# A change to a kernel

A Trainium2 kernel in Tile for eight cores. Each change is traced through the code before it is run; then its result is given, and at the end why.

## The inputs

From the reference program:

~~~python
D_MODEL = 1024
BATCH = 1
SEQ = 1024
DEPTH = 1
FOX_HEADS = 8
FOX_DIM = 64
FOX_W = FOX_HEADS * FOX_DIM
DSA_HEADS = 8
DSA_DIM = 64
DSA_W = DSA_HEADS * DSA_DIM
IDX_HEADS = 8
IDX_DIM = 64
TOPK_MAX = 256
D_FF = 2816
QB = 128
ALPHA = (2.0 * DEPTH) ** 0.25
BETA = (8.0 * DEPTH) ** -0.25
LN_EPS = 1e-5
NEG_INF = -1e30
IDX_SCALE = (IDX_HEADS ** -0.5) * (IDX_DIM ** -0.5)
IN_WIDTHS = (FOX_W, FOX_W, FOX_W, FOX_HEADS,
             DSA_W, DSA_W, DSA_W, IDX_HEADS * IDX_DIM, IDX_DIM, IDX_HEADS,
             D_MODEL, D_MODEL)
IN_SCALES = (1.0, 1.0, BETA, 1.0,
             1.0, 1.0, BETA, 1.0, 1.0, 1.0,
             1.0, 1.0)
N_IN = sum(IN_WIDTHS)
kernel_name = "fox_dsa_gated_hybrid_deepnorm"
_drawn_inputs = setup_float32
def setup_float32(seed: int = 0) -> dict:
    key = jax.random.key(0)
    keys = jax.random.split(key, 32)
    f32 = jnp.float32
    def nrm(k, shape, fan_in, scale=1.0):
        return jax.random.normal(k, shape, f32) * (scale * fan_in ** -0.5)
    x = jax.random.normal(keys[0], (BATCH, SEQ, D_MODEL), f32)
    in_keys = jax.random.split(keys[1], len(IN_WIDTHS))
    w_in = jnp.concatenate(
        [nrm(kk, (DEPTH, D_MODEL, w), D_MODEL, s)
         for kk, w, s in zip(in_keys, IN_WIDTHS, IN_SCALES)], axis=-1)
    b_forget = jax.random.uniform(keys[2], (DEPTH, FOX_HEADS), f32, 1.0, 6.0)
    w_branch_a = nrm(keys[3], (DEPTH, FOX_W, D_MODEL), FOX_W)
    w_branch_b = nrm(keys[4], (DEPTH, DSA_W, D_MODEL), DSA_W)
    w_out = nrm(keys[5], (DEPTH, D_MODEL, D_MODEL), D_MODEL, BETA)
    ln1_g = 1.0 + 0.02 * jax.random.normal(keys[6], (DEPTH, D_MODEL), f32)
    ln1_b = 0.02 * jax.random.normal(keys[7], (DEPTH, D_MODEL), f32)
    w_ffn_in = nrm(keys[8], (DEPTH, D_MODEL, 2 * D_FF), D_MODEL, BETA)
    w_ffn_out = nrm(keys[9], (DEPTH, D_FF, D_MODEL), D_FF, BETA)
    ln2_g = 1.0 + 0.02 * jax.random.normal(keys[10], (DEPTH, D_MODEL), f32)
    ln2_b = 0.02 * jax.random.normal(keys[11], (DEPTH, D_MODEL), f32)
    return {"x": x, "w_in": w_in, "b_forget": b_forget,
            "w_branch_a": w_branch_a, "w_branch_b": w_branch_b, "w_out": w_out,
            "ln1_g": ln1_g, "ln1_b": ln1_b,
            "w_ffn_in": w_ffn_in, "w_ffn_out": w_ffn_out,
            "ln2_g": ln2_g, "ln2_b": ln2_b}
def setup_float32(seed=0):
    import zlib
    import numpy as np
    out = dict(_drawn_inputs(seed))
    spreads = {}
    factors = {'ln1_g': 2.732, 'ln1_b': 2.854, 'ln2_g': 2.926, 'ln2_b': 2.83}
    for name, (base, spread) in spreads.items():
        noise = np.random.default_rng([zlib.crc32(name.encode()), seed]).standard_normal(out[name].shape)
        drawn = base * np.exp(spread * noise) if base else spread * noise
        out[name] = __import__('jax').numpy.asarray(drawn.astype(out[name].dtype))
    for name, factor in factors.items():
        out[name] = (out[name] * factor).astype(out[name].dtype)
    return out
def setup_inputs():
    return {k: jnp.asarray(v).astype(jnp.bfloat16) for k, v in setup_float32(0).items()}
~~~

## The kernel

This version passes the check below. Lines that stand in the diff are not repeated here, as marked.

~~~python
import numpy as np
import ml_dtypes
import concourse.tile as tile
import concourse.bass as bass
from concourse import mybir
BF = mybir.dt.bfloat16
F32 = mybir.dt.float32
ACT = mybir.ActivationFunctionType
ALU = mybir.AluOpType
AX = mybir.AxisListType
NEG = -1e30
# ... lines 12 to 19 stand in the diff
O_IQ, O_IK, O_IW, O_GA = 3080, 3592, 3656, 3664
def input_shard_spec():
    return {}
def _tables():
    bf = ml_dtypes.bfloat16
    i = np.arange(128)
    ident = np.eye(128, dtype=np.float32)
    tri_q = np.where(i[None, :] > i[:, None], NEG, 0.0)
# ... lines 28 to 35 stand in the diff
    alibi = np.zeros((8, 2, 1024), np.float32)
    for c in range(8):
        q = 256 * (3 - p // 32) + 32 * c + p % 32
        causal[c] = np.where(k[None, :] > q[:, None], NEG, 0.0)
        slope = 2.0 ** -(c + 1.0)
        alibi[c, 0] = slope * (8 * (k // 8))
        alibi[c, 1] = slope * (k % 8)
    return cbf, cf, causal.astype(bf), alibi.astype(bf)
def kernel(tc, ins, outs):
    nc = tc.nc
    V, S, T, G = nc.vector, nc.scalar, nc.tensor, nc.gpsimd
    GROUP = [list(range(8))]
    cbf_d, cf_d, causal_d, alibi_d = [
        nc.inline_tensor(a, name=n) for a, n in zip(_tables(), ("cbf", "cf", "causal", "alibi"))
    ]
    x, w_in, out = ins["x"][0], ins["w_in"][0], outs[0][0]
    pid = nc.sync.partition_id()
    with (
        tc.tile_pool(name="big", bufs=1) as big,
        tc.tile_pool(name="misc", bufs=1) as misc,
        tc.tile_pool(name="two", bufs=2) as two,
        tc.tile_pool(name="pb", bufs=3, space=bass.MemoryType.PSUM) as pb,
        tc.tile_pool(name="psm", bufs=2, space=bass.MemoryType.PSUM) as psm,
# ... lines 59 to 121 stand in the diff
        for t in range(4, 8):
            w = 128 - 32 * (t // 2)
            G.memset(PT[:, t, :].rearrange("p (c q) -> p c q", c=8)[:, :, w:96], 0.0)
        Qd = misc.tile([66, 8, 128], BF, name="Qd")
        G.memset(Qd[64:66, :, :], 1.0)
        flip = [0]
        def evac(out, in_, scale=None):
            flip[0] ^= 1
            if flip[0]:
                if scale is None:
                    V.tensor_copy(out, in_)
                else:
                    V.tensor_scalar(out, in_, scale, None, ALU.mult)
            else:
                S.activation(out, in_, ACT.Copy, scale=1.0 if scale is None else scale)
        def transpose_rows(dst, src, n, scale=None):
            ps = psm.tile([128, n, 128], BF, name="tp", tag="s")
            for k in range(n):
# ... lines 140 to 177 stand in the diff
            else:
# ... lines 179 to 221 stand in the diff
            for t in range(nt):
# ... lines 223 to 229 stand in the diff
            inc = cc.remote_dma_broadcast_einops(Kd[0:66], dksrc[:], remote_sem=recv, repeat="R p f -> S p R f")
            inc += cc.remote_dma_broadcast_einops(
# ... lines 232 to 240 stand in the diff
        Lp = misc.tile([128, 8], F32, name="Lp")
        zero8 = misc.tile([128, 8], F32, name="zero8")
        bff = misc.tile([128, 1], F32, name="bff")
        V.memset(zero8[:], 0.0)
        V.tensor_copy(bff[:], bfor[:])
        V.tensor_scalar(z[:], fl[:], bff[:], None, ALU.add)
        S.activation(e[:], z[:], ACT.Abs)
        S.activation(e[:], e[:], ACT.Exp, scale=-1.0)
        S.activation(e[:], e[:], ACT.Ln, bias=1.0)
        V.scalar_tensor_tensor(L[:], z[:], 0.0, e[:], ALU.min, ALU.subtract)
        V.tensor_tensor_scan(Lp[:], L[:], zero8[:], 0.0, ALU.add, ALU.add)
        V.tensor_sub(Lp[:], Lp[:], L[:])
        ps = psm.tile([128, 8], F32, name="cps", tag="s")
        T.matmul(ps[:], triU, L[:], start=True, stop=False)
        T.matmul(ps[:], ones_f, Lp[:], start=False, stop=True)
        negc = misc.tile([128, 8], F32, name="negc")
        S.mul(negc[:], ps[:], -1.0)
        chl = misc.tile([128, 8, 2], BF, name="chl")
        V.tensor_copy(chl[:, :, 0], negc[:])
        V.tensor_sub(negc[:], negc[:], chl[:, :, 0])
        V.tensor_copy(chl[:, :, 1], negc[:])
        V.tensor_sub(negc[:], negc[:], chl[:, :, 1])
        ps = pb.tile([128, 1024], F32, name="ps", tag="b")
        for t in range(8):
            T.matmul(ps[64:66, t * 128:(t + 1) * 128], chl[:, t, :], ident, start=True, stop=True, tile_position=(0, 64))
        S.copy(Kf[64:66, :], ps[64:66, :])
        ps = psm.tile([128, 4, 128], F32, name="dqp", tag="s")
        for m in range(4):
            for k in range(8):
                T.matmul(ps[:, m, :], wdq[:, k, m * 128:(m + 1) * 128], xrT[:, k, :], start=k == 0, stop=k == 7)
        qdv = Qd[0:64].rearrange("p (m two) r -> p m two r", two=2)
        S.activation(qdv[:, :, 0, :], ps[0:64], ACT.Copy, scale=0.125)
        S.activation(qdv[:, :, 1, :], ps[64:128], ACT.Copy, scale=0.125)
        nm = misc.tile([128, 8], F32, name="nm")
        D = misc.tile([128, 8, 128], BF, name="D")
        for i in range(8):
            n = (i + 1) * 128
            ps = pb.tile([128, 1024], F32, name="ps", tag="b")
            for lo in range(0, n, 512):
                hi = min(n, lo + 512)
# ... lines 281 to 287 stand in the diff
            for n in range(2):
                for k in range(8):
                    c0 = br * 1024 + n * 512
                    T.matmul(ps[:, n * 512:(n + 1) * 512], xrT[:, k, :], wg[:, k, c0:c0 + 512], start=k == 0, stop=k == 7)
            S.activation(tg[br][:], ps[:], ACT.Tanh, scale=0.5)
        Df = D[:].rearrange("p a b -> p (a b)")
        for t in range(8):
            q0 = 256 * (t // 2)
            ps = pb.tile([128, 1024], F32, name="ps", tag="b")
            for lo, hi in ((q0, 512), (max(512, q0), 1024)):
                if lo >= hi:
                    continue
                T.matmul(ps[:, lo:hi], Kf[:, t * 128:(t + 1) * 128], Qf[:, lo:hi], start=True, stop=False)
                diag = lo <= t * 128 < hi
                T.matmul(ps[:, lo:hi], ones_bf, Df[:, lo:hi], start=False, stop=not diag)
                if diag and t % 2:
                    T.matmul(ps[:, q0:q0 + 256], ident, neg_tri_k, start=False, stop=True)
                elif diag:
                    T.matmul(ps[:, q0:q0 + 128], ident, tri_k, start=False, stop=True)
            nj = 4 - t // 2
            S.activation(PT[:, t].rearrange("p (c g r) -> p g c r", c=8, g=4)[:, 0:nj][:, ::-1],
                         ps[:, q0:].rearrange("p (j c r) -> p j c r", j=nj, c=8), ACT.Exp, bias=negc[:, t:t + 1])
        def normalize(dst, ps, r):
            pv = ps[:].rearrange("p (b f) -> p b f", b=2)[:, :, 0:260].rearrange("p b (c d) -> p b c d", d=65)
            V.reciprocal(r[:].rearrange("p (b c) -> p b c", b=2), pv[:, :, :, 64])
            for b in range(2):
                V.tensor_tensor(dst[:, 4 * b:4 * b + 4, :], pv[:, b, :, 0:64],
                                r[:, 4 * b:4 * b + 4].unsqueeze(2).to_broadcast([128, 4, 64]), ALU.mult)
        oasrc = misc.tile([128, 8, 64], BF, name="oasrc")
        oarcv = misc.tile([128, 8, 64], BF, name="oarcv")
        ps = pb.tile([128, 1024], F32, name="ps", tag="b")
        for c in range(8):
            o0 = (c // 4) * 512 + (c % 4) * 65
            for t in PV_ORDER:
                w = 128 if t < 2 else 96
                T.matmul(ps[0:w, o0:o0 + 65], PT[:, t, c * 128:c * 128 + w], Vf[:, t, :], start=t == 0, stop=t == 1)
        ra = misc.tile([128, 8], F32, name="ra")
        normalize(oasrc, ps, ra)
        with tc.collective(replica_groups=GROUP, shared_outs=[oarcv[:]], sems=1) as cc:
# ... lines 327 to 337 stand in the diff
        mt = [big.tile([128, 512], F32, name=f"mt{i}", offset=B + 8192 + 2048 * i) for i in range(2)]
        def branch(oT, w, n):
            ps = psm.tile([128, 512], F32, name="bp", tag="s")
            for k in range(4):
                T.matmul(ps[:], oT[:, k, :], w[:, k, n * 512:(n + 1) * 512], start=k == 0, stop=k == 3)
            return ps
        transpose_rows(oaT[:], oarcv[:].rearrange("p h d -> p (h d)"), 4)
        for n in range(2):
            ps = branch(oaT, wa, n)
            V.scalar_tensor_tensor(mg[n][:], tg[0][:, n * 512:(n + 1) * 512], 1.0, ps[:], ALU.add, ALU.mult)
        segs, off = [], 0
        for t in range(8):
            w = 128 - 32 * (t // 2)
            if t == 4:
                off = 0
            segs.append((off, w))
            off += w
        mx = misc.tile([128, 8], F32, name="mx")
        Phs = [big.tile([128, 832], BF, name=f"Ph{i}", offset=B + 4096 + 1664 * i) for i in range(2)]
# ... lines 357 to 362 stand in the diff
                T.matmul(ps[:, n * 512:(n + 1) * 512], Qd[:, h, :], Kd[0:66, h, n * 512:(n + 1) * 512], start=True, stop=True)
# ... lines 364 to 372 stand in the diff
            for half in range(2):
                ps = psm.tile([128, 512], F32, name="stp", tag="s")
                for t in range(4 * half, 4 * half + 4):
                    o, w = segs[t]
                    T.matmul(ps[:, o:o + w], Kd[0:66, h, t * 128:(t + 1) * 128], Qd[:, h, 0:w], start=True, stop=False)
                    T.matmul(ps[:, o:o + w], Lh[:, t * 128:(t + 1) * 128], ident[:, 0:w], start=False, stop=True)
                if half == 0:
                    S.activation(Ph[:, 0:448], ps[:, 0:448], ACT.Exp)
                else:
                    for u in range(2):
                        w = 64 - 32 * u
                        S.activation(Ph[:, 448 + 192 * u:640 + 192 * u].rearrange("p (t w) -> p t w", t=2)[:, :, 0:w],
                                     ps[:, 128 * u:128 * u + 2 * w].rearrange("p (t w) -> p t w", t=2), ACT.Exp)
            o0 = (h // 4) * 512 + (h % 4) * 65
            for t in PV_ORDER:
                w = 128 if t < 2 else 96
                o = 128 * t if t < 2 else 96 * t + 64
                T.matmul(pso[0:w, o0:o0 + 65], Ph[:, o:o + w], Vd[:, h, t, :], start=t == 0, stop=t == 1)
# ... lines 391 to 398 stand in the diff
        for n in range(2):
            sl = slice(n * 512, (n + 1) * 512)
            ps = branch(obT, wb, n)
            V.scalar_tensor_tensor(mt[n][:], tg[1][:, sl], 1.0, ps[:], ALU.add, ALU.mult)
            V.tensor_add(merged[:, sl], mg[n][:], mt[n][:])
            transpose_rows(mT[:, 4 * n:4 * n + 4, :], merged[:, sl], 4, 0.5)
        def layer_stats(zt, tagn):
            st = misc.tile([128, 2, 6], F32, name=f"st{tagn}")
            mv = misc.tile([128, 2], F32, name=f"mv{tagn}")
            rs = misc.tile([128, 1], F32, name=f"rs{tagn}")
            for n in range(2):
                V.bn_stats(st[:, n, :], zt[:, n * 512:(n + 1) * 512])
            V.bn_aggr(mv[:], st[:].rearrange("p a b -> p (a b)"))
            V.tensor_scalar(rs[:], mv[:, 1:2], LN_EPS, None, ALU.add)
            G.tensor_tensor(rs[:], rs[:], mhalf[:], ALU.pow)
            return mv, rs
        mhalf = misc.tile([128, 1], F32, name="mhalf")
        G.memset(mhalf[:], -0.5)
# ... lines 417 to 429 stand in the diff
        ps = pb.tile([128, 1024], F32, name="ps", tag="b")
        for n in range(2):
            sl = slice(n * 512, (n + 1) * 512)
            for k in range(8):
                T.matmul(ps[:, sl], mT[:, k, :], wo[:, k, sl], start=k == 0, stop=k == 7)
        for n in range(2):
            sl = slice(n * 512, (n + 1) * 512)
            V.scalar_tensor_tensor(z1[:, sl], xr[:, sl], ALPHA, ps[:, sl], ALU.mult, ALU.add)
        mv, rs = layer_stats(z1, "1")
        y1 = misc.tile([128, 1024], BF, name="y1", tag="my")
        V.tensor_scalar(y1[:], z1[:], mv[:, 0:1], rs[:], ALU.subtract, ALU.mult)
        x1T = big.tile([128, 8, 128], BF, name="x1T", offset=C)
        x1a = big.tile([128, 1024], F32, name="x1a", offset=C + 2048)
        hT = big.tile([128, 22, 128], BF, name="hT", offset=C + 6144)
        every = [big.tile([128, 8, 512], BF, name=f"every{i}", offset=C + 12288 + 8192 * i) for i in range(2)]
        ps = psm.tile([128, 8, 128], BF, name="tp", tag="s")
        for k in range(8):
            T.transpose(ps[:, k, :], y1[:, k * 128:(k + 1) * 128], ident)
        for k in range(8):
            if k % 2:
                V.tensor_scalar(x1T[:, k, :], ps[:, k, :], g1c[:, k:k + 1], b1c[:, k:k + 1], ALU.mult, ALU.add)
# ... lines 451 to 467 stand in the diff
            V.tensor_tensor(hb[:, 0:w], sg[:, 0:w], ps[:, 512:512 + w], ALU.mult)
# ... lines 469 to 476 stand in the diff
        for n in range(2):
            sl = slice(n * 512, (n + 1) * 512)
            V.scalar_tensor_tensor(z2[:, sl], x1a[:, sl], ALPHA, psy[:, sl], ALU.mult, ALU.add)
        mv, rs = layer_stats(z2, "2")
        yo = misc.tile([128, 1024], BF, name="yo", tag="mo")
        ov = out.rearrange("(j c r) d -> j r c d", j=4, c=8)
        for n in range(2):
            sl = slice(n * 512, (n + 1) * 512)
            V.scalar_tensor_tensor(z2[:, sl], z2[:, sl], mv[:, 0:1], lnr[2][:, sl], ALU.subtract, ALU.mult)
            V.scalar_tensor_tensor(yo[:, sl], z2[:, sl], rs[:], lnr[3][:, sl], ALU.mult, ALU.add)
        with tc.collective(replica_groups=GROUP, shared_outs=[e[:] for e in every], sems=2) as cc:
            incs = [cc.remote_dma_broadcast_einops(every[n][:], yo[:, n * 512:(n + 1) * 512], remote_sem=cc.sems[n], repeat="R p f -> S p R f") for n in range(2)]
            for n in range(2):
                cc.wait_inc(cc.sems[n], incs[n], acquire=[every[n][:]])
        for n in range(2):
            for g in range(4):
                (nc.sync if g % 2 else nc.scalar).dma_start(out=ov[3 - g, :, :, n * 512:(n + 1) * 512], in_=every[n][32 * g:32 * g + 32])
~~~

## The check

Each version is built for the chip and then run in the instruction-level simulator with its race detector on. The run must end, and the outputs must be finite and agree with the reference within bounds. A version can fail by a data race, a semaphore race, a deadlock, NaN or inf, wrong values, a read of memory that it has not written, or a refusal by the build. The simulator fills memory that was never written with NaN and refuses most reads of bytes that still belong to an earlier tile. Tile gives a tile its slot at its first write; tiles of one tag take their slots in the order in which the code first writes them, while other ready work may be reordered; a deadlock over slots is found when the kernel is built.

## Change 1, to the kernel above

~~~diff
--- before.py
+++ after.py
@@ -12,8 +12,7 @@
 BIG = 2.0 ** 99
 ALPHA = 2.0 ** 0.25
 LN_EPS = 1e-5
-NBIS = 14
-TOPK = 256.0
+NTRI = 9
 PV_ORDER = (0, 2, 3, 4, 5, 6, 7, 1)
 O_FQ, O_FK, O_FV, O_FL = 0, 512, 1024, 1536
 O_DQ, O_DK, O_DV = 1544, 2056, 2568
@@ -28,8 +27,8 @@
     tri_k = np.where(i[:, None] > i[None, :], NEG, 0.0)
     ones = np.ones((128, 128))
     cbf = np.concatenate([ident, tri_q, np.full((128, 128), NEG), tri_k, ones], axis=1).astype(bf)
-    pow2 = np.broadcast_to(0.5 ** (np.arange(NBIS) + 1), (128, NBIS))
-    cf = np.concatenate([(i[:, None] <= i[None, :]).astype(np.float32), ones, pow2], axis=1).astype(np.float32)
+    pow3 = np.broadcast_to(3.0 ** np.arange(NTRI + 1), (128, NTRI + 1))
+    cf = np.concatenate([(i[:, None] <= i[None, :]).astype(np.float32), ones, pow3], axis=1).astype(np.float32)
     k = np.arange(1024)
     p = np.arange(128)
     causal = np.zeros((8, 128, 1024), np.float32)
@@ -59,63 +58,55 @@
     ):
         A, B, C = 0, 90112, 135168
         xs = big.tile([128, 8, 1024], BF, name="xs", offset=A)
+        wA = big.tile([128, 8, 128], BF, name="wA", offset=A + 16384)
+        wB = big.tile([128, 8, 128], BF, name="wB", offset=A + 18432)
+        wv = big.tile([128, 8, 129], BF, name="wv", offset=A + 20480)
         w_idx = big.tile([128, 8, 584], BF, name="w_idx", offset=A + 22656)
-        wqk = big.tile([128, 8, 128], BF, name="wqk", offset=A + 16384)
-        wki = big.tile([128, 8, 128], BF, name="wki", offset=A + 18432)
-        wv = big.tile([128, 8, 129], BF, name="wv", offset=A + 20480)
         wdq = big.tile([128, 8, 512], BF, name="wdq", offset=A + 32000)
         wg = big.tile([128, 8, 2048], BF, name="wg", offset=A + 40192)
         PT = big.tile([128, 8, 1024], BF, name="PT", offset=A + 72960)
         xT = big.tile([128, 8, 1024], BF, name="xT", offset=B)
         Kd = big.tile([128, 8, 1024], BF, name="Kd", offset=B + 16384)
         Vd = big.tile([128, 8, 8, 65], BF, name="Vd", offset=B + 32768)
-        wa = big.tile([128, 4, 1024], BF, name="wa", offset=C)
-        wb = big.tile([128, 4, 1024], BF, name="wb", offset=C + 8192)
+        score = big.tile([128, 1024], F32, name="score", offset=C)
+        scr = big.tile([128, 1024], F32, name="scr", offset=C + 4096)
+        Ac = big.tile([128, 1024], BF, name="Ac", offset=C + 8192)
+        Nb = big.tile([128, 1024], BF, name="Nb", offset=C + 10240)
+        cb = big.tile([128, 1024], BF, name="cb", offset=C + 12288)
+        diw = big.tile([128, 8, 128], BF, name="diw", offset=C + 14336)
         iqT = big.tile([66, 8, 128], BF, name="iqT", offset=C + 16384)
-        ikT = big.tile([66, 1024], BF, name="ikT", offset=C + 18432)
+        ikT = big.tile([66, 8, 128], BF, name="ikT", offset=C + 18432)
         dksrc = big.tile([66, 1024], BF, name="dksrc", offset=C + 20480)
         dvsrc = big.tile([128, 8, 65], BF, name="dvsrc", offset=C + 22528)
         Rs = [big.tile([128, 1024], BF, name=f"R{i}", offset=C + 24576 + 2048 * i) for i in range(2)]
+        iks = big.tile([64, 128], BF, name="iks", offset=C + 28672)
+        def after(a, b):
+            tc.add_manual_dep(a.ins, b.ins.name, mybir.DependencyInfo(mybir.DependencyClass.Sync, mybir.DependencyReason.DATA), reason="order")
         cbf = misc.tile([128, 640], BF, name="cbf")
-        cf = misc.tile([128, 256 + NBIS], F32, name="cf")
-        cb = big.tile([128, 1024], BF, name="cb", offset=A)
+        cf = misc.tile([128, 256 + NTRI + 1], F32, name="cf")
         ident, tri_q, _, tri_k, ones_bf = [cbf[:, i * 128:(i + 1) * 128] for i in range(5)]
         neg_tri_k = cbf[:, 256:512]
-        triU, ones_f, pow2 = cf[:, 0:128], cf[:, 128:256], cf[:, 256:256 + NBIS]
+        triU, ones_f, pow3 = cf[:, 0:128], cf[:, 128:256], cf[:, 256:257 + NTRI]
         xr = misc.tile([128, 1024], BF, name="xr")
         def wsl(lo, n):
             return w_in[:, lo:lo + n].rearrange("(k p) c -> p k c", p=128)
-        def whead(lo):
-            return w_in[:, bass.ds(pid * 64 + lo, 64)].rearrange("(k p) c -> p k c", p=128)
-        nc.sync.dma_start(out=cbf[:], in_=cbf_d[:, :])
+        def whead(lo, n=64):
+            return w_in[:, bass.ds(pid * 64 + lo, n)].rearrange("(k p) c -> p k c", p=128)
+        S.preload_act_table_set("natural_log_exp_and_others")
+        dma = nc.sync.dma_start
+        dma(out=cbf[:], in_=cbf_d[:, :])
         xv = x.rearrange("(j c r) d -> j c r d", j=4, c=8)
-        for t in range(8):
-            (nc.sync if t % 2 == 0 else G).dma_start(out=xs[:, t, :], in_=x[t * 128:(t + 1) * 128, :])
-        nc.sync.dma_start(out=wki[:, :, 64:128], in_=wsl(O_IK, 64))
-        nc.sync.dma_start(out=wki[:, :, 0:64], in_=whead(O_DK))
         for g in range(4):
-            nc.sync.dma_start(out=xr[32 * g:32 * g + 32, :], in_=xv[3 - g, bass.ds(pid, 1), :, :].rearrange("o r d -> (o r) d"))
-        nc.sync.dma_start(out=w_idx[:], in_=wsl(O_IQ, 584))
-        nc.sync.dma_start(out=cb[:], in_=causal_d[bass.ds(pid, 1), :, :].rearrange("o r d -> (o r) d"))
-        nc.sync.dma_start(out=cf[:], in_=cf_d[:, :])
-        nc.sync.dma_start(out=wv[:, :, 64:128], in_=whead(O_DV))
-        nc.sync.dma_start(out=wv[:, :, 0:64], in_=whead(O_FV))
-        nc.sync.dma_start(out=wv[:, :, 128:129], in_=w_in[:, bass.ds(pid + O_FL, 1)].rearrange("(k p) c -> p k c", p=128))
-        nc.sync.dma_start(out=dksrc[64:66, :], in_=alibi_d[bass.ds(pid, 1), :, :].rearrange("o r d -> (o r) d"))
-        nc.sync.dma_start(out=wqk[:, :, 0:64], in_=whead(O_FQ))
-        nc.sync.dma_start(out=wqk[:, :, 64:128], in_=whead(O_FK))
-        bfor = misc.tile([128, 1], BF, name="bfor")
-        nc.sync.dma_start(out=bfor[:], in_=ins["b_forget"][0:1, bass.ds(pid, 1)].to_broadcast([128, 1]))
-        nc.sync.dma_start(out=wdq[:], in_=wsl(O_DQ, 512))
-        for i in range(4):
-            nc.sync.dma_start(out=wg[:, :, i * 512:(i + 1) * 512], in_=wsl(O_GA + i * 512, 512))
-        nc.sync.dma_start(out=wa[:], in_=ins["w_branch_a"][0].rearrange("(k p) c -> p k c", p=128))
-        nc.sync.dma_start(out=wb[:], in_=ins["w_branch_b"][0].rearrange("(k p) c -> p k c", p=128))
+            dma(out=xr[32 * g:32 * g + 32, :], in_=xv[3 - g, bass.ds(pid, 1), :, :].rearrange("o r d -> (o r) d"))
+        for h in range(2):
+            dma(out=w_idx[:, 4 * h:4 * h + 4, :], in_=w_in[512 * h:512 * h + 512, O_IQ:O_IQ + 584].rearrange("(k p) c -> p k c", p=128))
+        for t in range(4):
+            dma(out=xs[:, t, :], in_=x[t * 128:(t + 1) * 128, :])
         Vf = misc.tile([128, 8, 65], BF, name="Vf")
         G.memset(Vf[:, :, 64:65], 1.0)
         G.memset(dvsrc[:, :, 64:65], 1.0)
-        Qf = misc.tile([66, 1024], BF, name="Qf")
-        Kf = misc.tile([66, 1024], BF, name="Kf")
+        Qf = misc.tile([66, 1024], BF, name="Qf", tag="qf")
+        Kf = misc.tile([66, 1024], BF, name="Kf", tag="kf")
         G.memset(Qf[64:66, :], 1.0)
         G.memset(iqT[64:66], 0.0)
         G.memset(ikT[64:66], 0.0)
@@ -140,38 +131,43 @@
                 T.transpose(ps[:, k, :], src[:, k * 128:(k + 1) * 128], ident)
             evac(dst, ps[:], scale)
         xrT = misc.tile([128, 8, 128], BF, name="xrT")
-        for t in range(8):
-            transpose_rows(xT[:, :, t * 128:(t + 1) * 128], xs[:, t, :], 8)
-        def proj_pair(w):
-            ps = pb.tile([128, 1024], F32, name="ps", tag="b")
-            for n in range(2):
-                for k in range(8):
-                    T.matmul(ps[:, n * 512:(n + 1) * 512], w[:, k, :], xT[:, k, n * 512:(n + 1) * 512], start=k == 0, stop=k == 7)
-            return ps
-        ps = proj_pair(wki)
-        transpose_rows(xrT[:], xr[:], 8)
-        V.tensor_copy(ikT[0:64, :], ps[64:128, :])
-        S.copy(dksrc[0:64, :], ps[0:64, :])
+        for h in range(2):
+            transpose_rows(xrT[:, 4 * h:4 * h + 4, :], xr[:, 512 * h:512 * h + 512], 4)
+        ps = psm.tile([72, 128], F32, name="ikp", tag="s")
+        for k in range(8):
+            T.matmul(ps[:], w_idx[:, k, 512:584], xrT[:, k, :], start=k == 0, stop=k == 7)
+        V.tensor_copy(iks[:], ps[0:64, :])
         ps = psm.tile([128, 4, 128], F32, name="iqp", tag="s")
         for m in range(4):
             for k in range(8):
                 T.matmul(ps[:, m, :], w_idx[:, k, m * 128:(m + 1) * 128], xrT[:, k, :], start=k == 0, stop=k == 7)
+        with tc.collective(replica_groups=GROUP, shared_outs=[ikT[0:64]], sems=1) as cc:
+            (recv,) = cc.sems
+            inc = cc.remote_dma_broadcast_einops(ikT[0:64], iks[:], remote_sem=recv, repeat="R p f -> S p R f")
+            cc.wait_inc(recv, inc, acquire=[ikT[0:64]])
         iqv = iqT[0:64].rearrange("p (m two) r -> p m two r", two=2)
+        S.copy(iqv[:, :, 1, :], ps[64:128])
         V.tensor_copy(iqv[:, :, 0, :], ps[0:64])
-        S.copy(iqv[:, :, 1, :], ps[64:128])
         ps = psm.tile([128, 8], F32, name="iwp", tag="s")
         for k in range(8):
             T.matmul(ps[:], xrT[:, k, :], w_idx[:, k, 576:584], start=k == 0, stop=k == 7)
         iw = misc.tile([128, 8], F32, name="iw")
         V.tensor_copy(iw[:], ps[:])
-        diw = big.tile([128, 8, 128], BF, name="diw", offset=A + 2048)
         for h in range(8):
             V.tensor_scalar(diw[:, h, :], ident, iw[:, h:h + 1], None, ALU.mult)
+        for t in range(4):
+            transpose_rows(xT[:, :, t * 128:(t + 1) * 128], xs[:, t, :], 8)
+        ikv = ikT[:].rearrange("p c (g r) -> p g c r", g=4)[:, ::-1]
+        def idx_scores(h):
+            ps = pb.tile([128, 1024], F32, name="ps", tag="b")
+            for n in range(2):
+                gate = T.matmul(ps[:, n * 512:(n + 1) * 512], iqT[:, h, :], ikv[:, 2 * n:2 * n + 2], start=True, stop=True)
+            return ps, gate
         acc = pb.tile([128, 1024], F32, name="acc", tag="b")
+        isc = {0: idx_scores(0), 1: idx_scores(1)}
+        gate = isc[0][1]
         for h in range(8):
-            ps = pb.tile([128, 1024], F32, name="ps", tag="b")
-            for n in range(2):
-                T.matmul(ps[:, n * 512:(n + 1) * 512], iqT[:, h, :], ikT[:, n * 512:(n + 1) * 512], start=True, stop=True)
+            ps = isc[h][0]
             R = Rs[h % 2]
             if h % 2:
                 V.tensor_scalar(R[:], ps[:], 0.0, None, ALU.max)
@@ -179,43 +175,79 @@
                 S.activation(R[:], ps[:], ACT.Relu)
             for n in range(2):
                 T.matmul(acc[:, n * 512:(n + 1) * 512], diw[:, h, :], R[:, n * 512:(n + 1) * 512], start=h == 0, stop=h == 7)
-        score = big.tile([128, 1024], F32, name="score", offset=A + 22656)
-        Am = big.tile([128, 1024], BF, name="Am", offset=B)
-        Bm = big.tile([128, 1024], BF, name="Bm", offset=B + 2048)
-        Xs = big.tile([128, 1024], F32, name="Xs", offset=B + 4096)
-        scr = big.tile([128, 1024], F32, name="scr", offset=B + 8192)
+            if h + 2 < 8:
+                isc[h + 2] = idx_scores(h + 2)
+        for t in range(4, 8):
+            after(dma(out=xs[:, t, :], in_=x[t * 128:(t + 1) * 128, :]), gate)
+        dma(out=cb[:], in_=causal_d[bass.ds(pid, 1), :, :].rearrange("o r d -> (o r) d"))
+        dma(out=cf[:], in_=cf_d[:, :])
+        dma(out=wA[:, :, 0:64], in_=whead(O_DK))
+        dma(out=wA[:, :, 64:128], in_=whead(O_FK))
+        dma(out=wv[:, :, 64:128], in_=whead(O_DV))
+        dma(out=wv[:, :, 0:64], in_=whead(O_FV))
+        dma(out=wv[:, :, 128:129], in_=w_in[:, bass.ds(pid + O_FL, 1)].rearrange("(k p) c -> p k c", p=128))
+        dma(out=dksrc[64:66, :], in_=alibi_d[bass.ds(pid, 1), :, :].rearrange("o r d -> (o r) d"))
+        dma(out=wB[:], in_=whead(O_FQ, 128))
+        bfor = misc.tile([128, 1], BF, name="bfor")
+        dma(out=bfor[:], in_=ins["b_forget"][0:1, bass.ds(pid, 1)].to_broadcast([128, 1]))
+        dma(out=wdq[:], in_=wsl(O_DQ, 512))
+        for i in range(4):
+            wgl = dma(out=wg[:, :, i * 512:(i + 1) * 512], in_=wsl(O_GA + i * 512, 512))
         hi0 = misc.tile([128, 1], F32, name="hi0")
         nlo = misc.tile([128, 1], F32, name="nlo")
         V.tensor_tensor_reduce(score[:], acc[:], cb[:], 1.0, -3e38, ALU.add, ALU.max, hi0[:])
         V.tensor_tensor_reduce(scr[:], cb[:], acc[:], 1.0, -3e38, ALU.subtract, ALU.max, nlo[:])
         rng = misc.tile([128, 1], F32, name="rng")
-        cnd = misc.tile([128, 1], F32, name="cnd")
-        cnt = misc.tile([128, 1], F32, name="cnt")
-        Wn = misc.tile([128, NBIS], F32, name="Wn")
-        V.tensor_add(rng[:], hi0[:], nlo[:])
+        SC = misc.tile([128, NTRI + 1], F32, name="SC")
+        NS = misc.tile([128, NTRI + 1], F32, name="NS")
+        cnt = misc.tile([128, NTRI + 1], F32, name="cnt")
+        sgn = misc.tile([128, NTRI], F32, name="sgn")
+        thr = misc.tile([128, NTRI + 1], F32, name="thr")
+        bia = misc.tile([128, NTRI + 1], F32, name="bia")
+        cst = misc.tile([128, NTRI, 2], F32, name="cst")
+        hh = misc.tile([128, NTRI, 2], F32, name="hh")
+        V.tensor_scalar(nlo[:], nlo[:], 0.0, None, ALU.max)
+        V.scalar_tensor_tensor(rng[:], hi0[:], 0.0, nlo[:], ALU.max, ALU.add)
         V.tensor_scalar(rng[:], rng[:], 1.0001, 1e-30, ALU.mult, ALU.add)
-        V.tensor_scalar(Wn[:], pow2, rng[:], None, ALU.mult)
-        pre = misc.tile([128, NBIS + 1], F32, name="pre")
-        gts = misc.tile([128, NBIS + 1], F32, name="gts")
-        G.memset(gts[:, 0:1], 0.0)
-        V.tensor_sub(pre[:, 0:1], Wn[:, 0:1], nlo[:])
-        cmpo = scr[:].bitcast(BF)[:, 0:1024]
-        for n in range(NBIS):
-            nxt = min(n + 1, NBIS - 1)
-            G.tensor_scalar(pre[:, n + 1:n + 2], gts[:, n:n + 1], pre[:, n:n + 1], Wn[:, nxt:nxt + 1], ALU.add, ALU.subtract)
-            V.scalar_tensor_tensor(cmpo, score[:], gts[:, n:n + 1], pre[:, n:n + 1].to_broadcast([128, 1024]),
-                                   ALU.subtract, ALU.is_ge, cnt[:])
-            V.scalar_tensor_tensor(gts[:, n + 1:n + 2], cnt[:], TOPK - 0.5, Wn[:, n:n + 1], ALU.is_ge, ALU.mult)
-        hic = misc.tile([128, 1], F32, name="hic")
-        V.tensor_add(cnd[:], pre[:, NBIS:NBIS + 1], gts[:, NBIS:NBIS + 1])
-        V.tensor_add(hic[:], cnd[:], Wn[:, NBIS - 1:NBIS])
+        V.reciprocal(rng[:], rng[:])
+        V.tensor_scalar(SC[:], pow3, rng[:], None, ALU.mult)
+        V.scalar_tensor_tensor(rng[:], nlo[:], -1.0, rng[:], ALU.mult, ALU.mult)
+        V.tensor_scalar(thr[:, 0:1], rng[:], 1.0 / 3, None, ALU.add)
+        V.tensor_scalar(bia[:, 0:1], rng[:], 2.0 / 3, None, ALU.add)
+        V.tensor_scalar(NS[:], SC[:], -1.0, None, ALU.mult)
+        cmpv = scr[:].bitcast(BF)[:, 0:1024]
+        for n in range(NTRI):
+            last = n == NTRI - 1
+            S.activation(Ac[:], score[:], ACT.Sign, bias=bia[:, n:n + 1], scale=NS[:, n:n + 1], accum_out=sgn[:, n:n + 1])
+            V.scalar_tensor_tensor(cmpv, score[:], SC[:, n:n + 1], thr[:, n:n + 1].to_broadcast([128, 1024]),
+                                   ALU.mult, ALU.is_ge, cnt[:, n:n + 1])
+            for i, o in enumerate((-1.05, 0.05) if last else (-2.0 / 3, -1.0 / 3)):
+                G.tensor_scalar(cst[:, n, i:i + 1], thr[:, n:n + 1], 3.0, o, ALU.mult, ALU.add)
+            V.scalar_tensor_tensor(hh[:, n, :], cnt[:, n:n + 1].to_broadcast([128, 2]), 255.5, cst[:, n, :], ALU.is_ge, ALU.add)
+            V.scalar_tensor_tensor(thr[:, n + 1:n + 2], sgn[:, n:n + 1], 512.5, hh[:, n, 0:1], ALU.is_le, ALU.add)
+            V.scalar_tensor_tensor(bia[:, n + 1:n + 2], sgn[:, n:n + 1], 512.5, hh[:, n, 1:2], ALU.is_le, ALU.add)
+        NbB = big.tile([128, 1024], BF, name="NbB", offset=C + 12288)
+        AcB = big.tile([128, 1024], BF, name="AcB", offset=C + 14336)
         MB = misc.tile([128, 1024], BF, name="MB")
-        V.tensor_scalar(Am[:], score[:], cnd[:], None, ALU.is_ge)
-        V.tensor_scalar(Bm[:], score[:], hic[:], None, ALU.is_ge, ALU.add, cnt[:])
-        V.tensor_tensor_scan(Xs[:], Am[:], Bm[:], cnt[:], ALU.add, ALU.subtract)
-        V.scalar_tensor_tensor(Bm[:], Xs[:], TOPK + 0.5, Bm[:], ALU.is_le, ALU.max)
-        V.tensor_tensor(MB[:], Bm[:], Am[:], ALU.mult)
-        V.tensor_scalar(MB[:], MB[:], 1.0, BIG, ALU.subtract, ALU.mult)
+        V.tensor_scalar(Ac[:], score[:], SC[:, NTRI:NTRI + 1], thr[:, NTRI:NTRI + 1], ALU.mult, ALU.is_lt)
+        V.scalar_tensor_tensor(Nb[:], score[:], SC[:, NTRI:NTRI + 1], bia[:, NTRI:NTRI + 1].to_broadcast([128, 1024]),
+                               ALU.mult, ALU.is_le, cnt[:, NTRI:NTRI + 1])
+        S.activation(AcB[:], Ac[:], ACT.Copy, scale=-BIG)
+        S.activation(NbB[:], Nb[:], ACT.Copy, scale=-BIG)
+        V.tensor_tensor_scan(scr[:], Ac[:], Nb[:], cnt[:, NTRI:NTRI + 1], ALU.add, ALU.subtract)
+        V.scalar_tensor_tensor(NbB[:], scr[:], 767.5, NbB[:], ALU.is_lt, ALU.mult)
+        tk = V.tensor_tensor(MB[:], NbB[:], AcB[:], ALU.min)
+        def proj_pair(w):
+            ps = pb.tile([128, 1024], F32, name="ps", tag="b")
+            for n in range(2):
+                for k in range(8):
+                    T.matmul(ps[:, n * 512:(n + 1) * 512], w[:, k, :], xT[:, k, n * 512:(n + 1) * 512], start=k == 0, stop=k == 7)
+            return ps
+        for t in range(4, 8):
+            transpose_rows(xT[:, :, t * 128:(t + 1) * 128], xs[:, t, :], 8)
+        ps = proj_pair(wA)
+        S.copy(Kf[0:64, :], ps[64:128, :])
+        G.tensor_copy(dksrc[0:64, :], ps[0:64, :])
         fl = misc.tile([128, 8], F32, name="fl")
         for t0, nt in ((0, 3), (3, 3), (6, 2)):
             ps = psm.tile([128, nt, 129], F32, name="vp", tag="s")
@@ -223,7 +255,7 @@
                 for k in range(8):
                     T.matmul(ps[:, t, :], xT[:, k, (t0 + t) * 128:(t0 + t + 1) * 128], wv[:, k, :], start=k == 0, stop=k == 7)
             S.copy(dvsrc[:, t0:t0 + nt, 0:64], ps[:, :, 64:128])
-            V.tensor_copy(Vf[:, t0:t0 + nt, 0:64], ps[:, :, 0:64])
+            G.tensor_copy(Vf[:, t0:t0 + nt, 0:64], ps[:, :, 0:64])
             V.tensor_copy(fl[:, t0:t0 + nt].unsqueeze(2), ps[:, :, 128:129])
         with tc.collective(replica_groups=GROUP, shared_outs=[Kd[0:66], Vd[:]], sems=1) as cc:
             (recv,) = cc.sems
@@ -232,9 +264,8 @@
                 Vd[:].rearrange("p h t d -> p h (t d)"), dvsrc[:].rearrange("p t d -> p (t d)"),
                 remote_sem=recv, repeat="R p f -> S p R f")
             cc.wait_inc(recv, inc, acquire=[Kd[0:66], Vd[:]])
-        ps = proj_pair(wqk)
+        ps = proj_pair(wB)
         S.activation(Qf[0:64, :], ps[0:64, :], ACT.Copy, scale=0.125)
-        S.copy(Kf[0:64, :], ps[64:128, :])
         z = misc.tile([128, 8], F32, name="z")
         e = misc.tile([128, 8], F32, name="e")
         L = misc.tile([128, 8], F32, name="L")
@@ -281,7 +312,7 @@
                 T.matmul(ps[:, lo:hi], Qf[:, i * 128:n], Kf[:, lo:hi], start=True, stop=hi < n)
             T.matmul(ps[:, n - 128:n], ident, tri_q, start=False, stop=True)
             V.reduce_max(nm[:, i:i + 1], ps[:, 0:n], axis=AX.X, negate=True)
-            V.tensor_scalar(D[:, i, :], ident, nm[:, i:i + 1], None, ALU.mult)
+            G.tensor_scalar(D[:, i, :], ident, nm[:, i:i + 1], None, ALU.mult)
         tg = [misc.tile([128, 1024], BF, name=f"tg{i}") for i in range(2)]
         for br in range(2):
             ps = pb.tile([128, 1024], F32, name="ps", tag="b")
@@ -327,11 +358,24 @@
             (recv,) = cc.sems
             inc = cc.remote_dma_broadcast_einops(oarcv[:], oasrc[:], remote_sem=recv, rearrange="R P S F -> S P R F")
             cc.wait_inc(recv, inc, acquire=[oarcv[:]])
-        win = [big.tile([128, 5632], BF, name=f"win{k}", offset=A + 11264 * k) for k in range(8)]
-        for k in (0, 1, 3, 4, 5, 6, 2, 7):
-            nc.sync.dma_start(out=win[k][:], in_=ins["w_ffn_in"][0, k * 128:(k + 1) * 128, :])
+        wa = big.tile([128, 4, 1024], BF, name="wa", offset=C)
+        wb = big.tile([128, 4, 1024], BF, name="wb", offset=C + 8192)
         wo = big.tile([128, 8, 1024], BF, name="wo", offset=C + 16384)
-        nc.sync.dma_start(out=wo[:], in_=ins["w_out"][0].rearrange("(k p) c -> p k c", p=128))
+        G.dma_start(out=wa[:], in_=ins["w_branch_a"][0].rearrange("(k p) c -> p k c", p=128))
+        G.dma_start(out=wb[:], in_=ins["w_branch_b"][0].rearrange("(k p) c -> p k c", p=128))
+        lnr = [misc.tile([128, 1024], BF, name=f"lnr{i}", tag=t) for i, t in enumerate(("qf", "kf", "l2", "l3"))]
+        prev = [dma(out=wo[:], in_=ins["w_out"][0].rearrange("(k p) c -> p k c", p=128)), wgl]
+        win = []
+        for i in range(6):
+            w = 512 if i < 5 else 256
+            win.append(big.tile([128, 8, 2, w], BF, name=f"win{i}", offset=A + 16384 * i))
+            for half in range(2):
+                c0 = half * 2816 + i * 512
+                d = dma(out=win[i][:, :, half, :], in_=ins["w_ffn_in"][0][:, c0:c0 + w].rearrange("(k p) c -> p k c", p=128))
+                after(d, prev[-2])
+                prev.append(d)
+        for i, n in enumerate(("ln1_g", "ln1_b", "ln2_g", "ln2_b")):
+            G.dma_start(out=lnr[i][:], in_=ins[n][0:1, :].to_broadcast([128, 1024]))
         oaT = misc.tile([128, 4, 128], BF, name="oaT")
         obT = misc.tile([128, 4, 128], BF, name="obT")
         mg = [big.tile([128, 512], F32, name=f"mg{i}", offset=B + 12288 + 2048 * i) for i in range(2)]
@@ -357,6 +401,8 @@
         for i in range(2):
             G.memset(Phs[i][:, 448:832], 0.0)
         pso = pb.tile([128, 1024], F32, name="pso", tag="b")
+        scd = big.tile([128, 1024], F32, name="scd", offset=B + 8192)
+        nmx = misc.tile([128, 8], F32, name="nmx")
         def dsa_scores(h):
             ps = pb.tile([128, 1024], F32, name="ps", tag="b")
             for n in range(2):
@@ -364,9 +410,13 @@
             return ps
         sps = {0: dsa_scores(0), 1: dsa_scores(1)}
         for h in range(8):
-            V.tensor_tensor_reduce(scr[:], sps[h][:], MB[:], 1.0, -3e38, ALU.add, ALU.max, mx[:, h:h + 1])
+            V.tensor_tensor_reduce(scd[:], sps[h][:], MB[:], 1.0, -3e38, ALU.add, ALU.max, mx[:, h:h + 1])
             Lh = big.tile([128, 1024], BF, name=f"Lh{h}", offset=B + 2048 * (h % 2))
-            V.tensor_scalar(Lh[:], MB[:], mx[:, h:h + 1], None, ALU.subtract)
+            if h % 2:
+                V.tensor_scalar(nmx[:, h:h + 1], mx[:, h:h + 1], -1.0, None, ALU.mult)
+                S.activation(Lh[:], MB[:], ACT.Identity, bias=nmx[:, h:h + 1])
+            else:
+                V.tensor_scalar(Lh[:], MB[:], mx[:, h:h + 1], None, ALU.subtract)
             if h + 2 < 8:
                 sps[h + 2] = dsa_scores(h + 2)
             Ph = Phs[h % 2]
@@ -391,8 +441,7 @@
         ob = misc.tile([128, 8, 64], BF, name="ob")
         rb = misc.tile([128, 8], F32, name="rb")
         normalize(ob, pso, rb)
-        sjunk = misc.tile([128, 1], F32, name="sjunk")
-        S.activation(sjunk[:], rb[:, 0:1], ACT.Silu)
+        S.preload_act_table_set("silu_and_others")
         transpose_rows(obT[:], ob[:].rearrange("p h d -> p (h d)"), 4)
         merged = misc.tile([128, 1024], BF, name="merged", tag="my")
         mT = misc.tile([128, 8, 128], BF, name="mT", tag="mo")
@@ -417,13 +466,9 @@
         g1c = misc.tile([128, 8], F32, name="g1c")
         b1c = misc.tile([128, 8], F32, name="b1c")
         lnb = misc.tile([128, 2, 8], BF, name="lnb")
-        lnr = [big.tile([128, 1024], BF, name=f"lnr{i}", offset=C + 28672 + 2048 * i) for i in range(2)]
-        lnr += [misc.tile([128, 1024], BF, name=f"lnr{i + 2}") for i in range(2)]
         with nc.allow_non_contiguous_dma("layer norm vectors"):
             nc.scalar.dma_start(out=lnb[:, 0, :], in_=ins["ln1_g"][0].rearrange("(k p) -> p k", p=128))
             nc.scalar.dma_start(out=lnb[:, 1, :], in_=ins["ln1_b"][0].rearrange("(k p) -> p k", p=128))
-        for i, n in enumerate(("ln1_g", "ln1_b", "ln2_g", "ln2_b")):
-            G.dma_start(out=lnr[i][:], in_=ins[n][0:1, :].to_broadcast([128, 1024]))
         V.tensor_copy(g1c[:], lnb[:, 0, :])
         V.tensor_copy(b1c[:], lnb[:, 1, :])
         z1 = big.tile([128, 1024], F32, name="z1", offset=C + 12288)
@@ -451,17 +496,17 @@
             else:
                 S.activation(x1T[:, k, :], ps[:, k, :], ACT.Identity, bias=b1c[:, k:k + 1], scale=g1c[:, k:k + 1])
         wf2 = big.tile([128, 22, 1024], BF, name="wf2", offset=B)
-        for i in range(2):
-            nc.sync.dma_start(out=wf2[:, 11 * i:11 * i + 11, :],
-                              in_=ins["w_ffn_out"][0, 1408 * i:1408 * (i + 1), :].rearrange("(k p) c -> p k c", p=128))
+        for k0, k1 in ((8, 12), (12, 17), (17, 22), (0, 4), (4, 8)):
+            d = dma(out=wf2[:, k0:k1, :], in_=ins["w_ffn_out"][0, 128 * k0:128 * k1, :].rearrange("(k p) c -> p k c", p=128))
+            after(d, prev[-2])
+            prev.append(d)
         psy = pb.tile([128, 1024], F32, name="psy", tag="b")
         for i in range(6):
             w = 512 if i < 5 else 256
             ps = pb.tile([128, 1024], F32, name="ps", tag="b")
             for half in range(2):
                 for k in range(8):
-                    c0 = half * 2816 + i * 512
-                    T.matmul(ps[:, half * 512:half * 512 + w], x1T[:, k, :], win[k][:, c0:c0 + w], start=k == 0, stop=k == 7)
+                    T.matmul(ps[:, half * 512:half * 512 + w], x1T[:, k, :], win[i][:, k, half, :], start=k == 0, stop=k == 7)
             sg = two.tile([128, 512], BF, name="sg")
             hb = two.tile([128, 512], BF, name="hb")
             S.activation(sg[:, 0:w], ps[:, 0:w], ACT.Silu)
@@ -469,8 +514,8 @@
             transpose_rows(hT[:, 4 * i:4 * i + w // 128, :], hb, w // 128)
         for n in range(2):
             sl = slice(n * 512, (n + 1) * 512)
-            for k in range(22):
-                T.matmul(psy[:, sl], hT[:, k, :], wf2[:, k, sl], start=k == 0, stop=k == 21)
+            for k in (*range(8, 22), *range(8)):
+                T.matmul(psy[:, sl], hT[:, k, :], wf2[:, k, sl], start=k == 8, stop=k == 7)
         V.tensor_tensor(x1a[:], y1[:], lnr[0][:], ALU.mult)
         V.tensor_tensor(x1a[:], x1a[:], lnr[1][:], ALU.add)
         z2 = x1a
~~~

### Trace

1. Hunks in order.
   - Constants: `NBIS`, `TOPK` go and `NTRI = 9` comes; `pow3` has 10 columns in `cf`.
   - Layout: `wA`, `wB`, `score`, `scr`, `Ac`, `Nb`, `cb`, `diw`, `iks` are placed in `big`; `ikT` becomes [66, 8, 128]; `wa` and `wb` move later; `after` adds Sync edges.
   - Loads: one `dma` queue; `Qf`, `Kf` get tags "qf", "kf".
   - Indexer: `ikT` is now broadcast by a collective; scores run two heads ahead through `isc`.
   - Bisection becomes nine ternary steps using `Sign` with `accum_out`, `cnt`, `thr`, `bia`; the mask comes from `Ac`, `Nb`, `AcB`, `NbB`.
   - Projection: `proj_pair(wA)` feeds `Kf` and `dksrc`; some copies move to `G`.
   - `D` moves to `G`.
   - FFN weights are loaded per column block in `win[i]`; `lnr` takes tags "qf", "kf".
   - DSA: `scd`, `nmx`, `Lh` split over V and S.
   - FFN: `wf2` in five chunks; k runs 8..21, then 0..7.

2. Offsets in the early part, in bytes per partition. `xs` takes 0..16384, `wA` 16384..18432, `wB` 18432..20480, `wv` 20480..22544, `w_idx` 22656..32000. From C: `score` 0..4096, `scr` 4096..8192, `Ac` 8192..10240, `Nb` 10240..12288, `cb` 12288..14336, `diw` 14336..16384, `iqT` to 18432, `ikT` to 20480, `dksrc` to 22528, `dvsrc` 22528..23568, `Rs` 24576..28672, `iks` 28672..28928. They are disjoint. `NbB` at C+12288 covers the old `cb`, whose last reads are the two `tensor_tensor_reduce` calls before it; `AcB` at C+14336 covers `diw`, last read in the `acc` matmuls. Both replacements are first written after those reads in code order.

3. Indexer shapes. `w_idx[:, k, 512:584]` is 72 columns, so `ps` [72, 128] matches; rows 0:64 are the index key and go to `iks`. The collective fills `ikT[0:64]` with sender c in dim 1. `ikv` is `p g c r` with g reversed: row group g holds queries 256*(3-g)+32c+r by `xv[3 - g]`, so reversing g gives natural key order. `ikv[:, 2n:2n+2]` is 512 columns. Rows 64:66 come from `G.memset(ikT[64:66], 0.0)`. The order agrees.

4. PSUM slots in `pb`, three of two banks each. `acc` is named first but first written at the h=0 accumulate, after `isc[0]` and `isc[1]`. Slots are then isc0, isc1, acc. At h=0 the relu reads isc0 and `idx_scores(2)` takes its slot; at h=3 `idx_scores(5)` takes isc3's; at h=7 nothing new is made. The new projection `ps` follow after isc slots are free. No cycle appears here.

5. Ternary search, first trip. With r = 1.0001*range, `SC[n]` = 3^n/r and `thr0` = -nlo/r + 1/3, so the V test is score*SC >= thr. `bia0` = -nlo/r + 2/3 and the scale is -SC, so `Sign` is of (bia - score*SC): it is positive below the upper cut. The sum is below - above = 1024 - 2*above, so `sgn <= 512.5` means above >= 255.75, that is 256. `cnt >= 255.5` says the same for the lower cut. Next: thr' = 3*thr - 2/3 + [cnt] + [sgn]. With u the scaled lower end and thr = u + 1/3, 3*thr - 2/3 = 3u + 1/3, so each hit moves one third. bia' uses 3*thr - 1/3, giving 3u + 2/3. A middle trip, n=4, repeats this with indices 5. At n=8 the offsets -1.05 and 0.05 give 3u - 0.05 and 3u + 1.05, a bracket slightly widened around the final third. Indices reach 9, inside the 10 columns.

6. The final mask. `Ac` = 1 below the lower bound; `Nb` = 1 at or under the upper bound, `cnt` = N its count. The scan starts at N and adds Ac - Nb, so at each position it is N minus the running number of bracket elements. Allowed ties number 256 - (1024 - N) = N - 768, so the element is kept while N - seen >= 768. `scr < 767.5` marks the excess, times `-BIG` where Nb is 1. `min` with `-BIG*Ac` masks the lower part. Rows with few causal keys have -1e30 scores below the lower cut, so Ac masks those. The logic closes on `ALU.is_lt, ALU.mult`.

7. The projection block: are the engines moved to `G` legal for their operands? `proj_pair` makes `ps = pb.tile([128, 1024], F32, name="ps", tag="b")`, and `pb` is opened with `space=bass.MemoryType.PSUM`. After `ps = proj_pair(wA)` comes `G.tensor_copy(dksrc[0:64, :], ps[0:64, :])`. The names at the top are `V, S, T, G = nc.vector, nc.scalar, nc.tensor, nc.gpsimd`, so this is a GpSimd instruction whose source is PSUM. The Trainium skill's PSUM page says that GpSimd has no PSUM read or write port, and that an operand in PSUM on that engine fails the back end's verifier. The engine is written out, so nothing reroutes it as `nc.any` would.

8. The value projection has the same form. `ps = psm.tile([128, nt, 129], F32, name="vp", tag="s")` is in `psm`, also PSUM, and `G.tensor_copy(Vf[:, t0:t0 + nt, 0:64], ps[:, :, 0:64])` reads it for (0,3), (3,3) and (6,2): three more illegal instructions. Two other `G` additions differ: `G.tensor_scalar(cst...)` reads `thr` in SBUF, and `G.tensor_scalar(D[:, i, :], ident, nm[:, i:i + 1], ...)` reads `cbf` and `nm`, both in `misc`. Those are legal.

9. Later hunks. `win` blocks 0..4 take 16384 bytes each and block 5 takes 8192, 90112 in all, ending at B exactly. `wa` at C and `wb` at C+8192 land on `score`..`diw`, whose readers precede. `wo` at C+16384 covers 16384 bytes to C+32768, over `iqT`, `dksrc` and `Rs`, all consumed. `scd` at B+8192..12288 ends where `mg` begins; it shares bytes with `mt` at the same offset, written after the DSA loop. `Phs` end at B+7424.

10. FFN. `win[i][:, k, half, :]` has w columns, 512 and at last 256, matching the output slice. The k order 8..21 then 0..7 starts at `k == 8` and stops at `k == 7`; each `wf2` chunk is loaded, 4+5+5+4+4 = 22. `lnr[0]` takes the "qf" slot after the last `Qf` read in the FoX loop, in SBUF of equal size. The `after` edges point from earlier instructions to later ones, so they form no cycle by themselves.

11. Weighing. The search, the mask and the layouts hold on the printed lines. The four GpSimd copies out of PSUM are certain on every schedule and are met while the kernel is built, before any simulated access. The forecast is a refusal by the build at `G.tensor_copy(dksrc[0:64, :], ps[0:64, :])`, or at the `Vf` copy of the same kind.

Verdict before the run: the build refuses it (chance of passing: 3 in 100).

### Result

The version was refused by the build.

~~~text
ValueError: I-508 (InstTensorCopy): ins[0], tensor 'ps_490', is in PSUM, which the Pool engine (nc.gpsimd) cannot read or write, and the compiler refuses it. Issue this instruction on nc.vector or nc.scalar, or give it a tensor in SBUF
~~~

## Trying a fix

Steps 7 and 8 found this. In I-508, `ps_490` is the tile named `ps` from `proj_pair(wA)`, copied by `G.tensor_copy` into `dksrc`. The three `vp` copies into `Vf` break the same rule. All four need an engine that reads PSUM; `nc.vector` is one, and the change leaves `Kf` to `nc.scalar`.

~~~diff
--- before.py
+++ after.py
@@ -248,5 +248,5 @@
         ps = proj_pair(wA)
         S.copy(Kf[0:64, :], ps[64:128, :])
-        G.tensor_copy(dksrc[0:64, :], ps[0:64, :])
+        V.tensor_copy(dksrc[0:64, :], ps[0:64, :])
         fl = misc.tile([128, 8], F32, name="fl")
         for t0, nt in ((0, 3), (3, 3), (6, 2)):
@@ -256,5 +256,5 @@
                     T.matmul(ps[:, t, :], xT[:, k, (t0 + t) * 128:(t0 + t + 1) * 128], wv[:, k, :], start=k == 0, stop=k == 7)
             S.copy(dvsrc[:, t0:t0 + nt, 0:64], ps[:, :, 64:128])
-            G.tensor_copy(Vf[:, t0:t0 + nt, 0:64], ps[:, :, 0:64])
+            V.tensor_copy(Vf[:, t0:t0 + nt, 0:64], ps[:, :, 0:64])
             V.tensor_copy(fl[:, t0:t0 + nt].unsqueeze(2), ps[:, :, 128:129])
         with tc.collective(replica_groups=GROUP, shared_outs=[Kd[0:66], Vd[:]], sems=1) as cc:
~~~

VectorE can read PSUM, and both outputs are in SBUF, so the four refused instructions become legal. No tile, size, offset or slot order changes, and Tile orders the ScalarE and VectorE reads of one bank. The remaining risk is a fault that the early refusal hid: the reversed four-dimensional `ikv` operand, the new collective, the late loads with their manual edges, or the ternary search. Each closes on the printed lines, so a pass is the likelier result. Chance of passing: 77 in 100.

The patched version passed the check.

The run confirms that the build accepts the four copies on `nc.vector` and that the rest passes with them; the patched version was not run on a chip. The patch cures the fault and gives up only the move of these copies to GpSimd. The two hunks were tested together, so the run proves neither alone.

## Why change 1 failed

The rule that decides the case is that GpSimd has no access to PSUM; the Trainium skill's PSUM page states it. Before the change, `S.copy(dksrc[0:64, :], ps[0:64, :])` and `V.tensor_copy(Vf[:, t0:t0 + nt, 0:64], ps[:, :, 0:64])` kept both reads on engines that can reach PSUM.

On a chip. The build refuses this version, so no program exists and nothing reaches a chip.

The trace in hindsight. Step 7 decided it: it followed `ps` to the pool `pb`, and `G` to `nc.gpsimd`. Step 8 found the same fault in three further instructions, and cleared `G.tensor_scalar` for `cst` and `D`, whose operands are in SBUF.

Step 11 left open which copy is met first; the tensor name in the message points to the `dksrc` copy. The patched version changes only these copies, so the search, the mask, the overlays and the FFN order passed the check there.

To carry over. When a change puts an instruction on `nc.gpsimd`, trace each operand, source or destination, back to its tile and check that its pool is not a PSUM pool.
